# A change to a kernel

A Trainium2 kernel in Tile. Each change is traced through the code before it is run; then its result is given, and at the end why.

## The inputs

From the reference program:

~~~python
D_MODEL = 2048
BATCH = 1
SEQ = 256
DEPTH = 1
CHUNK = 64
HEAD_DIM = 128
MIX_WIDTH = D_MODEL
N_HEADS_FOX = MIX_WIDTH // (2 * HEAD_DIM)
N_HEADS_SB = MIX_WIDTH // (2 * HEAD_DIM)
WIDTH_FOX = N_HEADS_FOX * HEAD_DIM
WIDTH_SB = N_HEADS_SB * HEAD_DIM
IN_COLS = 3 * WIDTH_FOX + N_HEADS_FOX + 3 * WIDTH_SB
D_FF = ((8 * D_MODEL // 3 + 255) // 256) * 256
CONV_WIDTH = 3
Q_BLOCK = 128
EPS = 1e-6
kernel_name = "fox_stickbreak_hybrid_convffn"
_drawn_inputs = setup_inputs
def setup_inputs(seed: int = 0) -> dict:
    key = jax.random.key(seed)
    ks = jax.random.split(key, 14)
    nrm = jax.random.normal
    f32 = jnp.float32
    return {
        "x": nrm(ks[0], (BATCH, SEQ, D_MODEL), f32),
        "attn_norm": 1.0 + 0.02 * nrm(ks[1], (DEPTH, D_MODEL), f32),
        "w_in": nrm(ks[2], (DEPTH, D_MODEL, IN_COLS), f32) * D_MODEL ** -0.5,
        "b_forget": 3.0 + 0.5 * nrm(ks[3], (DEPTH, N_HEADS_FOX), f32),
        "q_norm": 1.0 + 0.02 * nrm(ks[4], (DEPTH, HEAD_DIM), f32),
        "k_norm": 1.0 + 0.02 * nrm(ks[5], (DEPTH, HEAD_DIM), f32),
        "out_norm_fox": 1.0 + 0.02 * nrm(ks[6], (DEPTH, WIDTH_FOX), f32),
        "out_norm_sb": 1.0 + 0.02 * nrm(ks[7], (DEPTH, WIDTH_SB), f32),
        "w_out": nrm(ks[8], (DEPTH, MIX_WIDTH, D_MODEL), f32) * MIX_WIDTH ** -0.5,
        "ffn_norm": 1.0 + 0.02 * nrm(ks[9], (DEPTH, D_MODEL), f32),
        "w_up": nrm(ks[10], (DEPTH, D_MODEL, 2 * D_FF), f32) * D_MODEL ** -0.5,
        "conv_w": nrm(ks[11], (DEPTH, CONV_WIDTH, 2 * D_FF), f32) * CONV_WIDTH ** -0.5,
        "conv_b": 0.02 * nrm(ks[12], (DEPTH, 2 * D_FF), f32),
        "w_down": nrm(ks[13], (DEPTH, D_FF, D_MODEL), f32) * D_FF ** -0.5,
    }
def setup_inputs(seed=0):
    import zlib
    import numpy as np
    out = dict(_drawn_inputs(seed))
    spreads = {}
    factors = {'q_norm': 6.291,
     'k_norm': 5.396,
     'out_norm_fox': 5.074,
     'out_norm_sb': 5.313,
     'ffn_norm': 4.844,
     'conv_b': 5.169}
    for name, (base, spread) in spreads.items():
        noise = np.random.default_rng([zlib.crc32(name.encode()), seed]).standard_normal(out[name].shape)
        drawn = base * np.exp(spread * noise) if base else spread * noise
        out[name] = __import__('jax').numpy.asarray(drawn.astype(out[name].dtype))
    for name, factor in factors.items():
        out[name] = (out[name] * factor).astype(out[name].dtype)
    return out
~~~

## The kernel

This version passes the check below. Lines that stand in the diff are not repeated here, as marked.

~~~python
# ... lines 1 to 3 stand in the diff
from concourse import mybir
from concourse._compat import with_exitstack
F32 = mybir.dt.float32
F32R = mybir.dt.float32r
AF = mybir.ActivationFunctionType
ALU = mybir.AluOpType
AX = mybir.AxisListType
P = 128
D = 2048
S = 256
NT = S // P
KT = D // P
HD = 128
NH = 8
WF = NH * HD
IN_COLS = 6 * WF + NH
DFF = 5632
NFT = DFF // P
# ... lines 22 to 30 stand in the diff
def hybrid_layer(
    ctx: ExitStack,
    tc: tile.TileContext,
    x: bass.AP,
    attn_norm: bass.AP,
    w_in: bass.AP,
    b_forget: bass.AP,
    q_norm: bass.AP,
    k_norm: bass.AP,
    out_norm_fox: bass.AP,
    out_norm_sb: bass.AP,
    w_out: bass.AP,
    ffn_norm: bass.AP,
    w_up: bass.AP,
    conv_w: bass.AP,
    conv_b: bass.AP,
    w_down: bass.AP,
    cst: bass.AP,
    out: bass.AP,
):
    nc = tc.nc
    act, dve = nc.scalar, nc.vector
    act.preload_act_table_set("natural_log_exp_and_others")
    xf = x.rearrange("b s d -> (b s) d")
    of = out.rearrange("b s d -> (b s) d")
    wi, wo, wu, wd = w_in[0], w_out[0], w_up[0], w_down[0]
    const = ctx.enter_context(tc.tile_pool(name="const", bufs=1))
    wpool = ctx.enter_context(tc.tile_pool(name="wpool", bufs=3))
    big = ctx.enter_context(tc.tile_pool(name="big", bufs=1))
    small = ctx.enter_context(tc.tile_pool(name="small", bufs=4))
    psa = ctx.enter_context(tc.tile_pool(name="psa", bufs=4, space=bass.MemoryType.PSUM))
# ... lines 62 to 97 stand in the diff
        u = small.tile([P, n], F32, name="rs_u", tag=f"rs_u{n}")
        dve.tensor_scalar(a, ss, scale, EPS, op0=ALU.mult, op1=ALU.add)
        act.activation(y, a, AF.Ln)
        act.activation(y, y, AF.Exp, scale=-0.5)
        dve.tensor_tensor(u, a, y, op=ALU.mult)
        dve.tensor_tensor(u, u, y, op=ALU.mult)
# ... lines 104 to 146 stand in the diff
        lo = wpool.tile([P, 2048], F32R, name="w_lo", tag="w_lo", bufs=2)
        n = a * b
        r3 = raw[:, :n].rearrange("p (a b) -> p a b", a=a)
        with tc.high_priority(offset=AHEAD):
            nc.sync.dma_start(r3, src)
            act.copy(hi[:, :n], raw[:, :n])
            dve.tensor_tensor(lo[:, :n], raw[:, :n], f32(hi[:, :n]), op=ALU.subtract)
        return (
            hi[:, :n].rearrange("p (a b) -> p a b", a=a),
            lo[:, :n].rearrange("p (a b) -> p a b", a=a),
# ... lines 157 to 167 stand in the diff
                lh = lhs(k + i)
                for t in range(NT):
                    lhi = lh[:, 0, t * P : (t + 1) * P]
                    llo = lh[:, 1, t * P : (t + 1) * P]
                    o = acc[t][:, :cols]
                    nc.tensor.matmul(o, lhi, hi[:, i, :], start=first, stop=False)
# ... lines 174 to 256 stand in the diff
            o = oT[group * NH + h]
            act.activation(o[:, 0, :], po, AF.Identity, scale=g[:, h : h + 1])
            dve.scalar_tensor_tensor(
                o[:, 1, :], po, g[:, h : h + 1], f32(o[:, 0, :]), op0=ALU.mult, op1=ALU.subtract
            )
            if h == 0:
                act.activation(ssq[group], po, AF.Square)
            else:
# ... lines 265 to 270 stand in the diff
            cRh = tmp.tile([P, S], F32R, name="cRh", tag="t1", bufs=3)
# ... lines 272 to 282 stand in the diff
            l = small.tile([P, NT], F32, name="l", tag="l")
            pr = tmp.tile([P, 3, P], F32, name="pr", tag="pr")
            p0, p1 = pr[:, 0, :], pr[:, 1:3, :].rearrange("p a b -> p (a b)")
            act.activation(p0, s0, AF.Exp, bias=nm[:, 0:1], accum_out=l[:, 0:1])
            act.activation(p1, s1, AF.Exp, bias=nm[:, 1:2], accum_out=l[:, 1:2])
            rl = small.tile([P, NT], F32, name="rl", tag="rl")
# ... lines 289 to 317 stand in the diff
            ps = psb.tile([P, 3, P], F32, name="ps_z", tag="s")
            z0, z1 = ps[:, 0:2, :].rearrange("p a b -> p (a b)"), ps[:, 2, :]
            zz = ps.rearrange("p a b -> p (a b)")
            mm = nc.tensor.matmul
            mm(z0, k[:, :P], q, start=True, stop=False)
            mm(z1, k[:, P:], q[:, P:], start=False, stop=False)
            mm(ps[:, 0, :], identR, maskS, start=False, stop=False)
            mm(z1, identR, maskS, start=False, stop=True)
            e = tmp.tile([P, 3 * P], F32, name="e", tag="pr")
# ... lines 327 to 390 stand in the diff
    for u in up:
        dve.memset(u[:, 0:2], 0.0)
    n_up = 0
    def convolved(ps, f):
        nonlocal n_up
        u = up[n_up % nu]
        n_up += 1
        t2 = ff.tile([P, S], F32, name="t2", tag="t2", bufs=3)
        act.copy(t2, ps[:, S:])
        dve.tensor_tensor(t2, ps[:, :S], t2, op=ALU.add)
        dve.tensor_tensor(u[:, 2:], t2, R, op=ALU.mult)
        a = ff.tile([P, S], F32, name="cv", tag="cv", bufs=6)
        act.activation(
            a, u[:, 2:], AF.Identity, scale=ccol[:, 2, f : f + 1], bias=ccol[:, 3, f : f + 1]
        )
        for w in range(2):
            dve.scalar_tensor_tensor(
# ... lines 408 to 434 stand in the diff
        for f in range(f_lo, f_hi, 2):
            gate = up_pair(f)
            val = up_pair(NFT + f)
            for j in range(2):
                sg = ff.tile([P, S], F32, name="sg", tag="sg")
                act.activation(sg, gate[j], AF.Silu)
                dve.tensor_tensor(sg, sg, val[j], op=ALU.mult)
                g2 = ff.tile([P, 2, S], F32R, name="g2", tag="g2", bufs=24)
                act.copy(g2[:, 0, :], sg)
                dve.tensor_tensor(g2[:, 1, :], sg, f32(g2[:, 0, :]), op=ALU.subtract)
                gT[f + j] = g2
        for c in range(4):
            acc = token_major(lambda k: gT[f_lo + k], wd, f_lo, f_hi - f_lo, 512 * c, 512)
            for t in range(NT):
                xs = xt[t][:, c * 512 : (c + 1) * 512]
                dve.tensor_tensor(xs, acc[t], xs, op=ALU.add)
                if n_part == len(FFN_PARTS) - 1:
                    nc.sync.dma_start(of[t * P : (t + 1) * P, c * 512 : (c + 1) * 512], xs)
def _constants():
    import numpy as np
    c = np.zeros((P, C_COLS), np.float32)
    i, j = np.arange(P)[:, None], np.arange(P)[None, :]
    c[:, C_ID : C_ID + P] = i == j
    c[:, C_TRI : C_TRI + P] = i <= j
    c[:, C_ONE : C_ONE + P] = 1.0
    c[:, C_NTRI : C_NTRI + P] = np.where(i >= j, -1.0, 0.0)
    c[:, C_NONE : C_NONE + P] = -1.0
# ... lines 462 to 468 stand in the diff
    r[:, R_01] = p < 16
    r[:, R_2] = np.where((p >= 16) & (p < 24), -1.0, 0.0)
    r[:, R_3] = np.where((p >= 24) & (p < 32), -1.0, 0.0)
    for h in range(NH):
        r[:, R_H + h] = (p % NH == h) & (p < 32)
    return c
_INS = [
    "x", "attn_norm", "w_in", "b_forget", "q_norm", "k_norm", "out_norm_fox", "out_norm_sb",
    "w_out", "ffn_norm", "w_up", "conv_w", "conv_b", "w_down",
]
_OUTS = [((1, S, D), "float32")]
def kernel(**inputs):
    import numpy as _np
    import concourse.bacc as _bacc
    import concourse.tile as _tile
    from concourse import mybir as _mybir
    from concourse.bass_utils import run_bass_kernel_spmd as _run
    nc = _bacc.Bacc("TRN2", target_bir_lowering=False, num_devices=1)
    given = {name: _np.ascontiguousarray(inputs[name]) for name in _INS}
    given["cst"] = _constants()
    arrays, args = {}, []
    for name, a in given.items():
        arrays[f"in_{name}_dram"] = a
        args.append(nc.dram_tensor(f"in_{name}_dram", a.shape, _mybir.dt.from_np(a.dtype), kind="ExternalInput").ap())
    for i, (shape, dtype) in enumerate(_OUTS):
        dt = _mybir.dt.from_np(_np.dtype(dtype))
        args.append(nc.dram_tensor(f"out_{i}_dram", shape, dt, kind="ExternalOutput").ap())
    with _tile.TileContext(nc) as tc:
        hybrid_layer(tc, *args)
    r = _run(nc, [arrays], core_ids=[0])
    got = tuple(r.results[0][f"out_{i}_dram"] for i in range(len(_OUTS)))
    return got[0]
~~~

## The check

Each version is built for the chip and then run in the instruction-level simulator with its race detector on. The run must end, and the outputs must be finite and agree with the reference within bounds. A version can fail by a data race, a semaphore race, a deadlock, NaN or inf, wrong values, a read of memory that it has not written, or a refusal by the build. The simulator fills memory that was never written with NaN and refuses most reads of bytes that still belong to an earlier tile. Tile gives a tile its slot at its first write; tiles of one tag take their slots in the order in which the code first writes them, while other ready work may be reordered; a deadlock over slots is found when the kernel is built.

## Change 1, to the kernel above

~~~diff
--- before.py
+++ after.py
@@ -1,3 +1,4 @@
+from collections import deque
 from contextlib import ExitStack
 import concourse.bass as bass
 import concourse.tile as tile
@@ -22,9 +23,12 @@
 EPS = 1e-6
 BIG = -1.0e30
 QSCALE = HD ** -0.5
-C_ID, C_TRI, C_ONE, C_NTRI, C_NONE, C_MF, C_MS, C_ROW = (P * i for i in range(8))
+C_ID, C_TRI, C_ONE = (P * i for i in range(3))
+C_ROW = 3 * P
 R_A, R_B, R_C, R_01, R_2, R_3, R_H = 0, 1, 2, 3, 4, 5, 6
-C_COLS = C_ROW + R_H + NH
+C_MF = C_ROW + R_H + NH
+C_MS, C_NTRI, C_NONE = (C_MF + P * i for i in range(1, 4))
+C_COLS = C_MF + 4 * P
 AHEAD = 200
 FFN_PARTS = [(0, 16), (16, 32), (32, 44)]
 @with_exitstack
@@ -62,36 +66,33 @@
     psb = ctx.enter_context(tc.tile_pool(name="psb", bufs=2, space=bass.MemoryType.PSUM))
     def f32(t):
         return t.bitcast(F32)
-    cs = const.tile([P, C_COLS], F32, name="cs")
-    nc.scalar.dma_start(cs[:, :P], cst[:, :P])
-    xt = [big.tile([P, D], F32, name=f"xt{t}") for t in range(NT)]
-    for c in range(4):
-        for t in range(NT):
-            nc.sync.dma_start(
-                xt[t][:, c * 512 : (c + 1) * 512],
-                xf[t * P : (t + 1) * P, c * 512 : (c + 1) * 512],
-            )
+    NC2 = 2 * NFT
+    cs = const.tile([P, C_MF], F32, name="cs")
     prow = const.tile([50, P], F32, name="prow")
-    for r, (src, n) in enumerate(
-        ((attn_norm, KT), (ffn_norm, KT), (out_norm_fox, NH), (out_norm_sb, NH), (q_norm, 1), (k_norm, 1))
-    ):
-        r0 = (0, KT, 2 * KT, 2 * KT + NH, 2 * KT + 2 * NH, 2 * KT + 2 * NH + 1)[r]
-        nc.scalar.dma_start(prow[r0 : r0 + n, :], src[0].rearrange("(n p) -> n p", p=P))
-    nc.scalar.dma_start(cs[:, P:], cst[:, P:])
+    crow = const.tile([NC2, 4, P], F32, name="crow")
     bf = const.tile([P, NH], F32, name="bf")
-    nc.scalar.dma_start(bf, b_forget.to_broadcast([P, NH]))
-    NC2 = 2 * NFT
-    crow = const.tile([NC2, 4, P], F32, name="crow")
-    nc.scalar.dma_start(crow[:, :3, :], conv_w[0].rearrange("w (n p) -> n w p", p=P))
-    nc.scalar.dma_start(crow[:, 3, :], conv_b[0].rearrange("(n p) -> n p", p=P))
+    x2 = big.tile([P, NT, D], F32, name="x2")
+    xt = [x2[:, t, :] for t in range(NT)]
+    nc.sync.dma_start(cs[:, :P], cst[:, :P])
+    nc.sync.dma_start(prow[:KT, :], attn_norm[0].rearrange("(n p) -> n p", p=P))
     ident = cs[:, C_ID : C_ID + P]
     tri = cs[:, C_TRI : C_TRI + P]
     tri_one = cs[:, C_TRI : C_TRI + 2 * P]
     ones = cs[:, C_ONE : C_ONE + P]
-    ntri = cs[:, C_NTRI : C_NTRI + P]
-    none = cs[:, C_NONE : C_NONE + P]
     def row(i):
         return cs[:, C_ROW + i : C_ROW + i + 1]
+    def load_parameters(masks):
+        r0 = KT
+        for src, n in (
+            (ffn_norm, KT), (out_norm_fox, NH), (out_norm_sb, NH), (q_norm, 1), (k_norm, 1)
+        ):
+            nc.scalar.dma_start(prow[r0 : r0 + n, :], src[0].rearrange("(n p) -> n p", p=P))
+            r0 += n
+        nc.scalar.dma_start(cs[:, P:], cst[:, P:C_MF])
+        nc.scalar.dma_start(masks, cst[:, C_MF:])
+        nc.scalar.dma_start(bf, b_forget.to_broadcast([P, NH]))
+        nc.scalar.dma_start(crow[:, :3, :], conv_w[0].rearrange("w (n p) -> n w p", p=P))
+        nc.scalar.dma_start(crow[:, 3, :], conv_b[0].rearrange("(n p) -> n p", p=P))
     def rsqrt(out_, ss, scale, n):
         a = small.tile([P, n], F32, name="rs_a", tag=f"rs_a{n}")
         y = small.tile([P, n], F32, name="rs_y", tag=f"rs_y{n}")
@@ -104,43 +105,58 @@
         dve.tensor_scalar(u, u, -0.5, 1.5, op0=ALU.mult, op1=ALU.add)
         dve.tensor_tensor(out_, y, u, op=ALU.mult)
     pcol = const.tile([P, 50], F32, name="pcol")
-    pp = psb.tile([P, 512], F32, name="pp", tag="t")
-    nc.tensor.transpose(pp[:, :50], prow, ident[:50, :50])
-    dve.tensor_copy(pcol, pp[:, :50])
-    g_attn, g_ffn = pcol[:, 0:KT], pcol[:, KT : 2 * KT]
+    ga = const.tile([P, KT], F32, name="ga")
+    g_ffn = pcol[:, KT : 2 * KT]
     g_fox, g_sb = pcol[:, 2 * KT : 2 * KT + NH], pcol[:, 2 * KT + NH : 2 * KT + 2 * NH]
     g_q, g_k = pcol[:, 48:49], pcol[:, 49:50]
+    def columns(dst, rows, n):
+        pp = psb.tile([P, 512], F32, name="pp", tag="t")
+        nc.tensor.transpose(pp[:, :n], rows, ident[:n, :n])
+        dve.tensor_copy(dst, pp[:, :n])
     hT = big.tile([P, KT, 2, S], F32R, name="hT")
-    def transposed_split(src, c, g):
-        for k2 in range(2):
-            ps = psb.tile([P, 2, S], F32, name="ps_x", tag="t")
-            for j in range(2):
-                k = 4 * c + 2 * k2 + j
-                for t in range(NT):
-                    nc.tensor.transpose(
-                        ps[:, j, t * P : (t + 1) * P], src[t][:, k * P : (k + 1) * P], ident
-                    )
-            for j in range(2):
-                k = 4 * c + 2 * k2 + j
-                act.activation(hT[:, k, 0, :], ps[:, j, :], AF.Identity, scale=g[:, k : k + 1])
-                dve.scalar_tensor_tensor(
-                    hT[:, k, 1, :], ps[:, j, :], g[:, k : k + 1], f32(hT[:, k, 0, :]),
-                    op0=ALU.mult, op1=ALU.subtract,
+    def transposed_split(k, g):
+        ps = psb.tile([P, 2, S], F32, name="ps_x", tag="t")
+        for j in range(2):
+            for t in range(NT):
+                nc.tensor.transpose(
+                    ps[:, j, t * P : (t + 1) * P], xt[t][:, (k + j) * P : (k + j + 1) * P], ident
                 )
-    for c in range(4):
-        transposed_split(xt, c, g_attn)
-    def sums_of_squares(src, ss, c):
+        for j in range(2):
+            i = k + j
+            act.activation(hT[:, i, 0, :], ps[:, j, :], AF.Identity, scale=g[:, i : i + 1])
+            dve.scalar_tensor_tensor(
+                hT[:, i, 1, :], ps[:, j, :], g[:, i : i + 1], f32(hT[:, i, 0, :]),
+                op0=ALU.mult, op1=ALU.subtract,
+            )
+    def sums_of_squares(ss, c):
         for t in range(NT):
-            junk = small.tile([P, 512], F32, name="junk", tag="junk", bufs=1)
-            act.activation(junk, src[t][:, c * 512 : (c + 1) * 512], AF.Square, accum_out=ss[:, t, c : c + 1])
-    ss1 = const.tile([P, NT, 4], F32, name="ss1")
-    for c in range(4):
-        sums_of_squares(xt, ss1, c)
-    rstd1 = const.tile([P, NT], F32, name="rstd1")
-    ssum = small.tile([P, NT], F32, name="ssum", tag="ssum")
-    dve.tensor_reduce(ssum, ss1, axis=AX.X, op=ALU.add)
-    rsqrt(rstd1, ssum, 1.0 / D, NT)
-    ccol = const.tile([P, 4, NC2], F32, name="ccol")
+            junk = tmp.tile([P, 512], F32, name="junk", tag="raw", bufs=4)
+            act.activation(junk, xt[t][:, c * 512 : (c + 1) * 512], AF.Square, accum_out=ss[:, t, c : c + 1])
+    def token_factors(ss, n):
+        rstd = const.tile([P, NT], F32, name=f"rstd{n}")
+        ssum = small.tile([P, NT], F32, name="ssum", tag="ssum")
+        dve.tensor_reduce(ssum, ss, axis=AX.X, op=ALU.add)
+        rsqrt(rstd, ssum, 1.0 / D, NT)
+        dg = []
+        for t in range(NT):
+            dg.append(small.tile([P, P], F32, name="dg", tag="dg", bufs=2))
+            dve.tensor_scalar(dg[t], ident, rstd[:, t : t + 1], None, op0=ALU.mult)
+        return rstd, dg
+    def in_every_partition(dg, n):
+        R = const.tile([P, S], F32, name=f"R{n}")
+        pr = psb.tile([P, S], F32, name="pr", tag="t")
+        for t in range(NT):
+            nc.tensor.matmul(pr[:, t * P : (t + 1) * P], ones, dg[t], start=t == 0, stop=t == NT - 1)
+        dve.tensor_copy(R, pr)
+        return R
+    waiting = deque()
+    def step():
+        for g in list(waiting)[:2]:
+            if next(g, g) is g:
+                waiting.remove(g)
+    def finish():
+        while waiting:
+            step()
     def weights(src, a, b):
         raw = wpool.tile([P, 2048], F32, name="w_raw", tag="w_raw")
         hi = wpool.tile([P, 2048], F32R, name="w_hi", tag="w_hi", bufs=2)
@@ -157,11 +173,12 @@
         )
     def rows_of(w, k0, n, c0, cols):
         return w[k0 * P : (k0 + n) * P, c0 : c0 + cols].rearrange("(k p) c -> p k c", p=P)
-    def token_major(lhs, w, k0, nk, c0, cols):
+    def token_major(lhs, w, k0, nk, c0, cols, pieces=None, before=None):
         acc = [psa.tile([P, 512], F32, name=f"acc{t}", tag="acc") for t in range(NT)]
         k = 0
-        while k < nk:
-            n = min(4, nk - k)
+        for n in pieces or [4] * (nk // 4):
+            if before:
+                before(k, n)
             hi, lo = weights(rows_of(w, k0 + k, n, c0, cols), n, cols)
             for i in range(n):
                 first, last = k + i == 0, k + i == nk - 1
@@ -174,83 +191,63 @@
                     nc.tensor.matmul(o, lhi, lo[:, i, :], start=False, stop=False)
                     nc.tensor.matmul(o, llo, hi[:, i, :], start=False, stop=last)
             k += n
+            step()
+        return acc
+    n_acc = 0
+    def feature_major(w, c0):
+        nonlocal n_acc
+        acc = []
+        for j in range(2):
+            pool, tag = (psa, "acc") if n_acc % 3 else (psb, "s")
+            acc.append(pool.tile([P, 512], F32, name="pu", tag=tag))
+        n_acc += 1
+        for kh in range(2):
+            hi, lo = weights(rows_of(w, 8 * kh, 8, c0, 2 * P), 8, 2 * P)
+            for i in range(8):
+                k = 8 * kh + i
+                for j in range(2):
+                    fs = slice(j * P, (j + 1) * P)
+                    nc.tensor.matmul(
+                        acc[j], hi[:, i, fs], hT[:, k].rearrange("p a b -> p (a b)"),
+                        start=k == 0, stop=False,
+                    )
+                    nc.tensor.matmul(
+                        acc[j][:, S:], lo[:, i, fs], hT[:, k, 0, :], start=False, stop=k == KT - 1
+                    )
+            step()
         return acc
     with ExitStack() as actx:
         at = actx.enter_context(tc.tile_pool(name="at", bufs=1))
         tmp = actx.enter_context(tc.tile_pool(name="tmp", bufs=2))
-        identR = at.tile([P, P], F32R, name="identR")
-        maskF = at.tile([P, P], F32R, name="maskF")
-        maskS = at.tile([P, P], F32R, name="maskS")
-        dve.tensor_copy(identR, ident)
-        dve.tensor_copy(maskF, cs[:, C_MF : C_MF + P])
-        dve.tensor_copy(maskS, cs[:, C_MS : C_MS + P])
-        def project(c0, cols):
-            return token_major(lambda k: hT[:, k], wi, 0, KT, c0, cols)
+        def project(c0, cols, **kw):
+            return token_major(lambda k: hT[:, k], wi, 0, KT, c0, cols, **kw)
         def scaled(dst, ps, t):
             act.activation(dst, ps, AF.Identity, scale=rstd1[:, t : t + 1])
-        vA = at.tile([P, NT, WF], F32, name="vA")
-        lf = at.tile([P, NT, NH], F32, name="lf")
-        for j in range(3):
-            acc = project(2 * WF + 344 * j, 344)
-            n = 344 if j < 2 else 336
-            for t in range(NT):
-                scaled(vA[:, t, 344 * j : 344 * j + n], acc[t][:, :n], t)
-                if j == 2:
-                    dve.scalar_tensor_tensor(
-                        lf[:, t, :], acc[t][:, 336:344], rstd1[:, t : t + 1], bf,
-                        op0=ALU.mult, op1=ALU.add,
-                    )
-        la = tmp.tile([P, NT, NH], F32, name="la", tag="la")
-        act.activation(la, lf, AF.Abs)
-        act.activation(la, la, AF.Exp, scale=-1.0)
-        act.activation(la, la, AF.Ln, bias=1.0)
-        dve.scalar_tensor_tensor(lf, lf, 0.0, la, op0=ALU.min, op1=ALU.subtract)
-        lrep = tmp.tile([P, NT, 16, NH], F32, name="lrep", tag="t1", bufs=3)
-        for t in range(NT):
-            dve.tensor_copy(lrep[:, t], lf[:, t, :].unsqueeze(1).to_broadcast([P, 16, NH]))
-        pc = psb.tile([P, 512], F32, name="pc", tag="t")
-        l0 = lrep[:, 0].rearrange("p a b -> p (a b)")
-        l1 = lrep[:, 1].rearrange("p a b -> p (a b)")
-        nc.tensor.matmul(pc[:, :S], l0, tri_one, start=True, stop=False)
-        nc.tensor.matmul(pc[:, P:S], l1, tri, start=False, stop=True)
-        chi = at.tile([P, S], F32R, name="chi")
-        clo = tmp.tile([P, S], F32, name="clo", tag="t1", bufs=3)
-        act.copy(chi, pc[:, :S])
-        dve.tensor_tensor(clo, pc[:, :S], f32(chi), op=ALU.subtract)
-        cL = at.tile([P, S], F32R, name="cL")
-        cR = at.tile([P, S], F32, name="cR")
-        ct = tmp.tile([P, S], F32, name="ct", tag="t1", bufs=3)
-        dve.tensor_scalar(ct, clo, row(R_B), row(R_C), op0=ALU.mult, op1=ALU.add)
-        dve.scalar_tensor_tensor(cL, f32(chi), row(R_A), ct, op0=ALU.mult, op1=ALU.add)
-        ct2 = tmp.tile([P, S], F32, name="ct2", tag="t1", bufs=3)
-        dve.tensor_scalar(ct2, clo, row(R_3), row(R_01), op0=ALU.mult, op1=ALU.add)
-        dve.scalar_tensor_tensor(cR, f32(chi), row(R_2), ct2, op0=ALU.mult, op1=ALU.add)
         def to_heads(dst, rows, t, scale):
             ps = psb.tile([P, 4, P], F32, name="ps_h", tag="t")
             for h in range(4):
                 nc.tensor.transpose(ps[:, h, :], rows[:, h * HD : (h + 1) * HD], ident)
             act.activation(dst[:, :, t * P : (t + 1) * P], ps, AF.Identity, scale=scale)
-        gq = const.tile([P, 1], F32, name="gq")
-        dve.tensor_scalar(gq, g_q, QSCALE, None, op0=ALU.mult)
-        def fox_rows(c0, g, name):
-            dst = at.tile([P, 4, S], F32, name=name, tag="qk", bufs=4)
-            acc = project(c0, 512)
-            for t in range(NT):
-                raw = tmp.tile([P, 512], F32, name="raw", tag="raw", bufs=3)
+        def fox_rows(acc, dst, g):
+            rows = []
+            for t in range(NT):
+                raw = tmp.tile([P, 512], F32, name="raw", tag="raw", bufs=4)
                 scaled(raw, acc[t], t)
-                sq = tmp.tile([P, 512], F32, name="sq", tag="raw", bufs=3)
+                rows.append(raw)
+            for t in range(NT):
+                raw = rows[t]
+                r3 = raw.rearrange("p (h d) -> p h d", h=4)
+                sq = tmp.tile([P, 512], F32, name="sq", tag="raw", bufs=4)
                 dve.tensor_tensor(sq, raw, raw, op=ALU.mult)
                 ss = small.tile([P, 4], F32, name="ss", tag="ss")
                 dve.tensor_reduce(ss, sq.rearrange("p (h d) -> p h d", h=4), axis=AX.X, op=ALU.add)
                 r = small.tile([P, 4], F32, name="r", tag="r")
                 rsqrt(r, ss, 1.0 / HD, 4)
-                nrm = tmp.tile([P, 512], F32, name="nrm", tag="raw", bufs=3)
-                dve.tensor_tensor(
-                    nrm.rearrange("p (h d) -> p h d", h=4), raw.rearrange("p (h d) -> p h d", h=4),
-                    r.unsqueeze(2).to_broadcast([P, 4, HD]), op=ALU.mult,
-                )
-                to_heads(dst, nrm, t, g)
-            return dst
+                dve.tensor_tensor(r3, r3, r.unsqueeze(2).to_broadcast([P, 4, HD]), op=ALU.mult)
+            yield
+            for t in range(NT):
+                to_heads(dst, rows[t], t, g)
+                yield
         oT = [at.tile([P, 2, S], F32R, name=f"oT{h}") for h in range(2 * NH)]
         ssq = [at.tile([P, S], F32, name=f"ssq{i}") for i in range(2)]
         def attended(po, h, g, group):
@@ -265,6 +262,74 @@
                 sq = tmp.tile([P, S], F32, name="osq", tag="t1", bufs=3)
                 act.activation(sq, po, AF.Square)
                 dve.tensor_tensor(ssq[group], ssq[group], sq, op=ALU.add)
+        xp = xf.rearrange("(t p) d -> p t d", p=P)
+        def opening(k, n):
+            nc.sync.dma_start(x2[:, :, k * P : (k + n) * P], xp[:, :, k * P : (k + n) * P])
+            if k == 0:
+                columns(ga, prow[:KT, :], KT)
+            for j in range(k, k + n, 2):
+                transposed_split(j, ga)
+        acc_q0 = project(0, 512, pieces=(2, 2, 4, 4, 4), before=opening)
+        masks = tmp.tile([P, 4 * P], F32, name="masks", tag="raw", bufs=4)
+        load_parameters(masks)
+        ss1 = const.tile([P, NT, 4], F32, name="ss1")
+        for c in range(4):
+            sums_of_squares(ss1, c)
+        rstd1, dg1 = token_factors(ss1, 1)
+        columns(pcol, prow, 50)
+        identR = at.tile([P, P], F32R, name="identR")
+        masksR = at.tile([P, 4 * P], F32R, name="masksR")
+        dve.tensor_copy(identR, ident)
+        dve.tensor_copy(masksR, masks)
+        maskF, maskS, ntri = masksR[:, :P], masksR[:, P : 2 * P], masksR[:, 2 * P :]
+        gq = const.tile([P, 1], F32, name="gq")
+        dve.tensor_scalar(gq, g_q, QSCALE, None, op0=ALU.mult)
+        def heads_tile(name):
+            return at.tile([P, 4, S], F32, name=name, tag="qk", bufs=4)
+        qT0 = heads_tile("qA0")
+        waiting.append(fox_rows(acc_q0, qT0, gq))
+        step()
+        vA = at.tile([P, NT, WF], F32, name="vA")
+        lf = at.tile([P, NT, NH], F32, name="lf")
+        for j in range(3):
+            acc = project(2 * WF + 344 * j, 344)
+            n = 344 if j < 2 else 336
+            for t in range(NT):
+                scaled(vA[:, t, 344 * j : 344 * j + n], acc[t][:, :n], t)
+                if j == 2:
+                    dve.scalar_tensor_tensor(
+                        lf[:, t, :], acc[t][:, 336:344], rstd1[:, t : t + 1], bf,
+                        op0=ALU.mult, op1=ALU.add,
+                    )
+        chi = at.tile([P, S], F32R, name="chi")
+        cL = at.tile([P, S], F32R, name="cL")
+        cR = at.tile([P, S], F32, name="cR")
+        def gates():
+            la = tmp.tile([P, NT, NH], F32, name="la", tag="la")
+            act.activation(la, lf, AF.Abs)
+            act.activation(la, la, AF.Exp, scale=-1.0)
+            act.activation(la, la, AF.Ln, bias=1.0)
+            dve.scalar_tensor_tensor(lf, lf, 0.0, la, op0=ALU.min, op1=ALU.subtract)
+            lrep = tmp.tile([P, NT, 16, NH], F32, name="lrep", tag="t1", bufs=3)
+            for t in range(NT):
+                dve.tensor_copy(lrep[:, t], lf[:, t, :].unsqueeze(1).to_broadcast([P, 16, NH]))
+            yield
+            pc = psb.tile([P, 512], F32, name="pc", tag="t")
+            l0 = lrep[:, 0].rearrange("p a b -> p (a b)")
+            l1 = lrep[:, 1].rearrange("p a b -> p (a b)")
+            nc.tensor.matmul(pc[:, :S], l0, tri_one, start=True, stop=False)
+            nc.tensor.matmul(pc[:, P:S], l1, tri, start=False, stop=True)
+            clo = tmp.tile([P, S], F32, name="clo", tag="t1", bufs=3)
+            act.copy(chi, pc[:, :S])
+            dve.tensor_tensor(clo, pc[:, :S], f32(chi), op=ALU.subtract)
+            ct = tmp.tile([P, S], F32, name="ct", tag="t1", bufs=3)
+            dve.tensor_scalar(ct, clo, row(R_B), row(R_C), op0=ALU.mult, op1=ALU.add)
+            dve.scalar_tensor_tensor(cL, f32(chi), row(R_A), ct, op0=ALU.mult, op1=ALU.add)
+            ct2 = tmp.tile([P, S], F32, name="ct2", tag="t1", bufs=3)
+            dve.tensor_scalar(ct2, clo, row(R_3), row(R_01), op0=ALU.mult, op1=ALU.add)
+            dve.scalar_tensor_tensor(cR, f32(chi), row(R_2), ct2, op0=ALU.mult, op1=ALU.add)
+        waiting.append(gates())
+        step()
         def fox_head(h, qT, kT):
             ps = psb.tile([P, 3, P], F32, name="ps_s", tag="s")
             q, k = qT[:, h % 4, :], kT[:, h % 4, :]
@@ -272,11 +337,11 @@
             dve.tensor_scalar(cRh, cR, row(R_H + h), None, op0=ALU.mult)
             s0, s1 = ps[:, 0, :], ps[:, 1:3, :].rearrange("p a b -> p (a b)")
             nc.tensor.matmul(s0, q[:, :P], k[:, :P], start=True, stop=False)
+            nc.tensor.matmul(s1, q[:, P:], k, start=False, stop=False)
+            nc.tensor.matmul(s0, identR, maskF, start=False, stop=False)
+            nc.tensor.matmul(ps[:, 2, :], identR, maskF, start=False, stop=False)
             nc.tensor.matmul(s0, cL[:, :P], cRh[:, :P], start=False, stop=False)
-            nc.tensor.matmul(s0, identR, maskF, start=False, stop=False)
-            nc.tensor.matmul(s1, q[:, P:], k, start=False, stop=False)
-            nc.tensor.matmul(s1, cL[:, P:], cRh, start=False, stop=False)
-            nc.tensor.matmul(ps[:, 2, :], identR, maskF, start=False, stop=True)
+            nc.tensor.matmul(s1, cL[:, P:], cRh, start=False, stop=True)
             nm = small.tile([P, NT], F32, name="nm", tag="nm")
             dve.tensor_reduce(nm[:, 0:1], s0, axis=AX.X, op=ALU.max, negate=True)
             dve.tensor_reduce(nm[:, 1:2], s1, axis=AX.X, op=ALU.max, negate=True)
@@ -289,29 +354,43 @@
             dve.reciprocal(rl, l)
             dve.tensor_scalar(p0, p0, rl[:, 0:1], None, op0=ALU.mult)
             dve.tensor_scalar(p1, p1, rl[:, 1:2], None, op0=ALU.mult)
+            yield
             pt = psb.tile([P, 3, P], F32, name="ps_p", tag="s")
             for i in range(3):
                 nc.tensor.transpose(pt[:, i, :], pr[:, i, :], ident)
             pT = tmp.tile([P, 3, P], F32, name="pT", tag="pT")
             act.copy(pT, pt)
+            yield
             po = psb.tile([P, S], F32, name="ps_o", tag="t")
             hs = slice(h * HD, (h + 1) * HD)
             nc.tensor.matmul(po, vA[:, 0, hs], pT[:, 0:2, :].rearrange("p a b -> p (a b)"), start=True, stop=False)
             nc.tensor.matmul(po[:, P:], vA[:, 1, hs], pT[:, 2, :], start=False, stop=True)
             attended(po, h, g_fox, 0)
         for half in range(2):
-            qT = fox_rows(512 * half, gq, f"qA{half}")
-            kT = fox_rows(WF + 512 * half, g_k, f"kA{half}")
+            if half:
+                qT = heads_tile("qA1")
+                waiting.append(fox_rows(project(512, 512), qT, gq))
+                step()
+            else:
+                qT = qT0
+            kT = heads_tile(f"kA{half}")
+            waiting.append(fox_rows(project(WF + 512 * half, 512), kT, g_k))
+            step()
             for h in range(4 * half, 4 * half + 4):
-                fox_head(h, qT, kT)
+                waiting.append(fox_head(h, qT, kT))
         B0 = 3 * WF + NH
-        def sb_rows(c0, scale, name):
-            dst = at.tile([P, 4, S], F32, name=name, tag="qk", bufs=4)
-            acc = project(c0, 512)
-            for t in range(NT):
-                raw = tmp.tile([P, 512], F32, name="raw", tag="raw", bufs=3)
-                scaled(raw, acc[t], t)
-                to_heads(dst, raw, t, scale)
+        R1 = in_every_partition(dg1, 1)
+        R1q = const.tile([P, S], F32, name="R1q")
+        dve.tensor_scalar(R1q, R1, QSCALE, None, op0=ALU.mult)
+        def sb_heads(c0, scale, name):
+            dst = heads_tile(name)
+            for i in range(0, 4, 2):
+                acc = feature_major(wi, c0 + i * P)
+                for j in range(2):
+                    t2 = tmp.tile([P, S], F32, name="t2", tag="t1", bufs=3)
+                    act.copy(t2, acc[j][:, S:])
+                    dve.tensor_tensor(t2, acc[j][:, :S], t2, op=ALU.add)
+                    dve.tensor_tensor(dst[:, i + j, :], t2, scale, op=ALU.mult)
             return dst
         def sb_head(h, qT, kT, v):
             q, k = qT[:, h % 4, :], kT[:, h % 4, :]
@@ -327,64 +406,69 @@
             act.activation(e, zz, AF.Abs)
             act.activation(e, e, AF.Exp, scale=-1.0)
             act.activation(e, e, AF.Ln, bias=1.0)
-            sp = tmp.tile([P, 3, P], F32, name="sp", tag="sp")
-            dve.scalar_tensor_tensor(
-                sp.rearrange("p a b -> p (a b)"), zz, 0.0, e, op0=ALU.max, op1=ALU.add
-            )
-            mm(z0, ntri, sp[:, 0:2, :].rearrange("p a b -> p (a b)"), start=False, stop=False, skip_group_check=True)
-            mm(ps[:, 1, :], none, sp[:, 2, :], start=False, stop=False, skip_group_check=True)
-            mm(z1, ntri, sp[:, 2, :], start=False, stop=True, skip_group_check=True)
+            sp = tmp.tile([P, 3 * P], F32, name="sp", tag="sp", bufs=1)
+            dve.scalar_tensor_tensor(sp, zz, 0.0, e, op0=ALU.max, op1=ALU.add)
+            sps = tmp.tile([P, 2, 3 * P], F32R, name="sps", tag="sps")
+            act.copy(sps[:, 0, :], sp)
+            dve.tensor_tensor(sps[:, 1, :], sp, f32(sps[:, 0, :]), op=ALU.subtract)
+            yield
+            for i in range(2):
+                s = sps[:, i, :]
+                mm(z0, ntri[:, :P], s[:, : 2 * P], start=False, stop=False, skip_group_check=True)
+                mm(ps[:, 1, :], ntri[:, P:], s[:, 2 * P :], start=False, stop=False, skip_group_check=True)
+                mm(z1, ntri[:, :P], s[:, 2 * P :], start=False, stop=i == 1, skip_group_check=True)
             w = tmp.tile([P, 3, P], F32, name="w", tag="pT")
             act.activation(w, ps, AF.Exp)
+            yield
             po = psb.tile([P, S], F32, name="ps_o", tag="t")
             hs = slice((h % 4) * HD, (h % 4 + 1) * HD)
             mm(po, v[:, 0, hs], w[:, 0:2, :].rearrange("p a b -> p (a b)"), start=True, stop=False)
             mm(po[:, P:], v[:, 1, hs], w[:, 2, :], start=False, stop=True)
             attended(po, h, g_sb, 1)
         for half in range(2):
-            qT = sb_rows(B0 + 512 * half, QSCALE, f"qB{half}")
-            kT = sb_rows(B0 + WF + 512 * half, 1.0, f"kB{half}")
-            v = at.tile([P, NT, 512], F32, name=f"vB{half}", tag="vB", bufs=2)
+            qT = sb_heads(B0 + 512 * half, R1q, f"qB{half}")
+            kT = sb_heads(B0 + WF + 512 * half, R1, f"kB{half}")
+            v = at.tile([P, NT, 512], F32, name=f"vB{half}", tag="vB", bufs=1)
             acc = project(B0 + 2 * WF + 512 * half, 512)
             for t in range(NT):
                 scaled(v[:, t, :], acc[t], t)
             for h in range(4 * half, 4 * half + 4):
-                sb_head(h, qT, kT, v)
+                waiting.append(sb_head(h, qT, kT, v))
         ss2 = const.tile([P, NT, 4], F32, name="ss2")
+        def next_rows(c):
+            for k in range(4 * c, 4 * c + 4, 2):
+                transposed_split(k, g_ffn)
+            yield
         for group in range(2):
             rg = const.tile([P, NT], F32, name=f"rg{group}")
-            pg = psb.tile([P, NT], F32, name="pg", tag="t")
-            for t in range(NT):
-                nc.tensor.matmul(
-                    pg[:, t : t + 1], ssq[group][:, t * P : (t + 1) * P], ones[:, 0:1],
-                    start=t == 0, stop=t == NT - 1,
-                )
-            rsqrt(rg, pg, 1.0 / WF, NT)
+            if group == 1:
+                finish()
             for c in range(4):
                 acc = token_major(lambda k: oT[group * NH + k], wo, group * NH, NH, 512 * c, 512)
+                if c == 0:
+                    pg = psb.tile([P, NT], F32, name="pg", tag="t")
+                    for t in range(NT):
+                        nc.tensor.matmul(
+                            pg[:, t : t + 1], ssq[group][:, t * P : (t + 1) * P], ones[:, 0:1],
+                            start=t == 0, stop=t == NT - 1,
+                        )
+                    rsqrt(rg, pg, 1.0 / WF, NT)
                 for t in range(NT):
                     xs = xt[t][:, c * 512 : (c + 1) * 512]
                     dve.scalar_tensor_tensor(
                         xs, acc[t], rg[:, t : t + 1], xs, op0=ALU.mult, op1=ALU.add
                     )
                 if group == 1:
-                    transposed_split(xt, c, g_ffn)
-                    sums_of_squares(xt, ss2, c)
-    rstd2 = const.tile([P, NT], F32, name="rstd2")
-    ssum2 = small.tile([P, NT], F32, name="ssum2", tag="ssum")
-    dve.tensor_reduce(ssum2, ss2, axis=AX.X, op=ALU.add)
-    rsqrt(rstd2, ssum2, 1.0 / D, NT)
-    R = const.tile([P, S], F32, name="R")
-    pr2 = psb.tile([P, S], F32, name="pr2", tag="t")
-    for t in range(NT):
-        dg = small.tile([P, P], F32, name="dg", tag="dg", bufs=2)
-        dve.tensor_scalar(dg, ident, rstd2[:, t : t + 1], None, op0=ALU.mult)
-        nc.tensor.matmul(pr2[:, t * P : (t + 1) * P], ones, dg, start=t == 0, stop=t == NT - 1)
-    dve.tensor_copy(R, pr2)
-    for i in range(4):
-        pc = psb.tile([P, 512], F32, name="pcc", tag="t")
-        nc.tensor.transpose(pc[:, :NC2], crow[:, i, :], ident[:NC2, :NC2])
-        dve.tensor_copy(ccol[:, i, :], pc[:, :NC2])
+                    sums_of_squares(ss2, c)
+                    waiting.append(next_rows(c))
+    rstd2, dg2 = token_factors(ss2, 2)
+    ccol = const.tile([P, 4, NC2], F32, name="ccol")
+    R = None
+    def convolution_parameters():
+        for i in range(4):
+            pc = psb.tile([P, 512], F32, name="pcc", tag="t")
+            nc.tensor.transpose(pc[:, :NC2], crow[:, i, :], ident[:NC2, :NC2])
+            dve.tensor_copy(ccol[:, i, :], pc[:, :NC2])
     ff = ctx.enter_context(tc.tile_pool(name="ff", bufs=2))
     nu = 6
     up = [ff.tile([P, 2 + S], F32, name=f"up{i}") for i in range(nu)]
@@ -408,27 +492,12 @@
                 a, u[:, w : w + S], ccol[:, w, f : f + 1], a, op0=ALU.mult, op1=ALU.add
             )
         return a
-    n_acc = 0
     def up_pair(f0):
-        nonlocal n_acc
-        acc = []
-        for j in range(2):
-            pool, tag = (psa, "acc") if n_acc % 3 else (psb, "s")
-            acc.append(pool.tile([P, 512], F32, name="pu", tag=tag))
-        n_acc += 1
-        for kh in range(2):
-            hi, lo = weights(rows_of(wu, 8 * kh, 8, f0 * P, 2 * P), 8, 2 * P)
-            for i in range(8):
-                k = 8 * kh + i
-                for j in range(2):
-                    fs = slice(j * P, (j + 1) * P)
-                    nc.tensor.matmul(
-                        acc[j], hi[:, i, fs], hT[:, k].rearrange("p a b -> p (a b)"),
-                        start=k == 0, stop=False,
-                    )
-                    nc.tensor.matmul(
-                        acc[j][:, S:], lo[:, i, fs], hT[:, k, 0, :], start=False, stop=k == KT - 1
-                    )
+        nonlocal R
+        acc = feature_major(wu, f0 * P)
+        if R is None:
+            R = in_every_partition(dg2, 2)
+            convolution_parameters()
         return [convolved(acc[j], f0 + j) for j in range(2)]
     gT = {}
     for n_part, (f_lo, f_hi) in enumerate(FFN_PARTS):
@@ -462,7 +531,7 @@
     c[:, C_MF : C_MF + P] = np.where(j > i, BIG, 0.0)
     c[:, C_MS : C_MS + P] = np.where(i >= j, BIG, 0.0)
     p = np.arange(P)
-    r = c[:, C_ROW:]
+    r = c[:, C_ROW:C_MF]
     r[:, R_A] = p < 8
     r[:, R_B] = (p >= 8) & (p < 16)
     r[:, R_C] = (p >= 16) & (p < 32)
~~~

### Trace

1. Inventory, in diff order.
- Imports: adds `deque`.
- Constants: C_ROW moves to 3P=384, C_MF to 398, followed by MS, NTRI and NONE; `cs` shrinks to 398 columns.
- Loads: x becomes one tile `x2`; parameters load later through `load_parameters(masks)`; `masks` sits in tag "raw".
- Helpers: `columns`, a pairwise `transposed_split`, `sums_of_squares` on tag "raw", `token_factors`, `in_every_partition`, and the `waiting`/`step`/`finish` queue.
- `token_major`: pieces, a `before` hook, and a `step()` per piece. `feature_major`: PSUM tags "acc" or "s", with a `step()` per half.
- `fox_rows`, `gates`, `fox_head`, `sb_head` and `next_rows` become generators; `raw` gets 4 slots, `sp` 1, `vB` 1.
- `fox_head`: matmul order changes. `sb_head`: `sps` split in F32R.
- Output projection: `finish()` at group 1, `pg` moved. FFN: R and `ccol` are made after the first accumulation.
- `_constants`: r spans C_ROW:C_MF.

2. Constants. Columns 0, 128 and 256 are ID, TRI and ONE, so `tri_one` still spans TRI and ONE. Row flags take 14 columns, 384 to 397, and C_MF = 384+6+8 = 398. `masks` gets MF, MS, NTRI, NONE; `ntri = masksR[:, 2 * P :]` gives NTRI in its first P columns and NONE in the next. `r = c[:, C_ROW:C_MF]` is a view of 14 columns. These agree.

3. Opening. `before(k, n)` runs with k = 0, 2, 4, 8, 12 and n = 2, 2, 4, 4, 4, which totals 16. Each call loads its x columns, then writes hT[k..k+n-1] ahead of the matmuls that read them. `columns(ga, prow[:KT, :], KT)` reads 16 loaded rows with a 16 by 16 identity. Does `columns(pcol, prow, 50)` read unloaded rows? `load_parameters(masks)` precedes it and fills 16+8+8+1+1 = 34 further rows. Closed.

4. Tag "raw", 4 slots: `masks` takes one until `masksR` is copied. Eight `junk` tiles rotate through the other three, each free after its activation. `fox_rows` then holds two rows and uses two transient squares, with `masks` read by then. No circular wait appears.

5. Queue mechanics. `for g in list(waiting)[:2]:` advances the first two generators once each. A generator runs only when `next` is called, so its instructions are traced at that moment. Tile takes read and write dependencies from that trace order. The question is whether a consumer at place 2 can run ahead of its producer at place 1.

6. `fox_rows` needs four calls. The first scales and normalises. The second does `to_heads` for t=0, since the `yield` is inside the third loop. The third does t=1, and the fourth ends it. `to_heads` writes `dst[:, :, t * P : (t + 1) * P]`, so the right half of a heads tile is written only in the third call.

7. First trips. Fq0 is appended and its first call runs in the explicit `step()`. The j=0 projection has four pieces and so four steps: Fq0 calls 2, 3 and 4, then an empty step. Thus qA0 is complete. j=1 and j=2 find an empty queue. `gates` gets its first call explicitly, and its second, final call in the first step of the kA0 projection; chi, cL and cR are complete. The remaining three steps are empty.

8. Now kA0. `waiting.append(fox_rows(project(WF + 512 * half, 512), kT, g_k))` appends only after the projection, so Fk0 gets only call 1 from the `step()` after it. Then `waiting.append(fox_head(h, qT, kT))` appends four heads with no step. The queue is [Fk0, h0, h1, h2, h3], and no byte of kA0 is written.

9. half=1 evaluates `project(512, 512)` before its append. Its first `step()` takes [Fk0, h0]. Fk0 call 2 writes columns 0..127 of kA0. Then h0 call 1 runs. Does `fox_head` yield before its matmuls? Its first `yield` follows `dve.tensor_scalar(p1, p1, rl[:, 1:2], ...)`. So this call issues `nc.tensor.matmul(s1, q[:, P:], k, start=False, stop=False)`, where `k = kT[:, 0, :]` has all 256 columns.

10. Columns 128..255 of kA0 are written by Fk0 call 3, in the second step. In the trace the read comes first, so the later write becomes a write-after-read: it must wait for the matmul, not the reverse. Reordering cannot repair this. kA0 is the second of four "qk" slots in pool `at`, and only qA0 preceded it, so nothing earlier fills those bytes. The matmul reads a never-written half of k. Its scores feed the row maximum and the exponentials in the same call.

11. Does the rest of the sequence hide it? Step 2 is Fk0 call 3 and h0 call 2, which transposes the already computed `pr`; the scores are not recomputed. Step 3 ends both, and step 4 starts h1 and h2 with kA0 complete. Head 0 alone is hit in this half. Later, Fk1 call 1 runs explicitly with heads 4..7 behind it, and the first `feature_major` step pairs Fk1 call 2 with h4 call 1. The same read recurs in kA1.

12. Slots, briefly. During half 1, Fq1 starts in the second step of the next projection, beside h3, so the four "acc" slots hold two live pairs at most there. Could `feature_major` on tag "s" deadlock with heads? A fox head frees its "s" tile within a stage. Sb stage 2 takes no new "s" slot, so it can be scheduled ahead of a blocked accumulator. No cycle was found.

13. `fox_head` PSUM order: s0 has `start=True`, clearing the bits of its bank. s1 then overwrites where bits are clear, and masks and gates add after that. The Trainium skill's PSUM page states that overwrite-or-add rule. `sb_head` adds the high and low parts onto z with set bits. Both sides are F32R. Closed.

14. Late hT. `next_rows(0..2)` run inside the following projection's steps. `next_rows(3)` runs in the step after kh=0 of the first `feature_major`, before kh=1 reads hT[12..15]. Here producer precedes consumer. Closed.

15. `pg` reads `ssq[0]` after two steps of the group 0 projection. Whether every head of that group is through by then is not needed for the finding, but group 1 is guarded by `finish()`.

16. Weighing. The read in step 9 follows from the Python order of generator calls and occurs on every schedule. NaN would be its consequence, but the first fault is the read of the unwritten right half of kA0 by head 0. The build has no visible objection beforehand. The forecast is a read of never-written memory.

Verdict before the run: it reads memory that it has not written, or goes out of bounds (chance of passing: 4 in 100).

### Result

The version read memory that it had not written, or went out of bounds.

~~~text
RuntimeError: Attempt to read data for sbuf tensor kA0_806 (id: 125) accessed memory that's partially uninitialized
~~~

## Trying a fix

Steps 9 and 10 found it: tensor kA0_806 (id 125), "partially uninitialized", is the half-written kA0. The key rows must be complete before the adjacent head starts. Dropping the inner `yield` of `fox_rows` supplies that for kA0 and kA1 alike, and keeps the queue.

~~~diff
--- before.py
+++ after.py
@@ -248,5 +248,4 @@
             for t in range(NT):
                 to_heads(dst, rows[t], t, g)
-                yield
         oT = [at.tile([P, 2, S], F32R, name=f"oT{h}") for h in range(2 * NH)]
         ssq = [at.tile([P, S], F32, name=f"ssq{i}") for i in range(2)]
~~~

The second call of `fox_rows` now writes both halves and ends before h0 or h4 runs in the same step. Queries finish earlier still. The two `ps_h` tiles fit the two "t" slots. Head calls shift by up to two steps, yet each "qk" slot's readers are traced before its reuse, and the stick-breaking steps keep their pairing. A hidden numerical or race fault remains the main risk. Chance of passing: 87 in 100.

The patched version passed the check.

The run confirms that the printed program, with the inner `yield` gone, builds and agrees with the reference; it was not run on a chip. The patch cures the fault: both halves are traced before the head beside them reads. It gives up the pause between the two token blocks of `fox_rows` and the one after the second, for queries as well as keys, and keeps the queue. No second patch is needed for kA1, which uses the same generator.

## Why change 1 failed

The deciding rule is the code's trace order: a write traced after a read waits for that read and cannot feed it. The check adds its refusal of bytes never written.

Before the change, `fox_rows` returned a finished `dst` before `fox_head(h, qT, kT)` was called.

A chip would be harmed: by the code's order, the scores would use whatever bytes lay in the right half.

The trace in hindsight. The forecast was right. Step 9 decided it, and the call counts in steps 6 to 11 hold on a recount: four for `fox_rows`, two for `gates`, three for a fox head.

Step 11's second fault, the same read in kA1, was never reached by the failing run. The patched version lacks it, because both key tiles come from the one generator.

Step 12's "No cycle was found" was a short search. The patched version built and ran, and by the code's counts its stick-breaking heads fall in the same steps as before; its fox heads partly start up to two steps earlier. Step 15 left its wait unproved, and the finding did not need it.

To carry over. When straight-line code becomes generators advanced several at a time, count the calls each producer needs before it has written the bytes that a consumer reads. Then check that no consumer queued behind it reads those bytes before that write is traced.
